# A change to a kernel

A Trainium2 kernel in raw Bass. Each change is traced through the code before it is run; then its result is given, and at the end why.

## The inputs

From the reference program:

~~~python
D_MODEL = 1024
BATCH = 1
SEQ = 512
DEPTH = 2
GRID_W = 64
CTX_LEN = 256
N_MIXERS = 3
DN_ALPHA = (2 * DEPTH) ** 0.25
DN_BETA = (8 * DEPTH) ** -0.25
LN_EPS = 1e-5
RK_HEAD = 64
RK_HEADS = D_MODEL // RK_HEAD
RK_DECAY_LORA = 64
RK_ICLR_LORA = 64
RK_GATE_LORA = 128
RK_DECAY_SCALE = math.exp(-0.5)
RK_GN_EPS = 64e-5
POOL_WINDOWS = (2, 4, 8, 16)
POOL_GROUP = D_MODEL // len(POOL_WINDOWS)
GDN_HEAD = 128
GDN_HEADS = D_MODEL // GDN_HEAD
GDN_CONV = 4
GDN_CHUNK = 64
GDN_NORM_EPS = 1e-6
GDN_IN = 4 * D_MODEL + 4 * GDN_HEADS
D_FF = 2816
N_EXPERTS = 8
TOP_K = 2
D_FF_EXPERT = 1408
N_RWKV_LAYERS = len(range(0, DEPTH, N_MIXERS))
N_POOL_LAYERS = len(range(1, DEPTH, N_MIXERS))
N_GDN_LAYERS = len(range(2, DEPTH, N_MIXERS))
N_DENSE_LAYERS = len(range(0, DEPTH, 2))
N_MOE_LAYERS = len(range(1, DEPTH, 2))
DEPTH_2 = 1
HEAD_DIM = 64
MIX_WIDTH = D_MODEL
WIDTH_A = MIX_WIDTH // 2
WIDTH_B = MIX_WIDTH - WIDTH_A
N_HEADS_A = WIDTH_A // HEAD_DIM
CONV_WIDTH = 3
def setup_inputs(seed=0):
    out = dict(first_inputs(seed))
    for name, value in second_inputs(seed + 1).items():
        if name != "x":
            out[name + "_2"] = value
    return out
def setup_inputs(seed=0):
    import zlib
    import numpy as np
    out = dict(_drawn_inputs(seed))
    spreads = {}
    factors = {'ctx': 5.675,
     'c_ctx': 5.844,
     'rk_w1': 3.408,
     'rk_w2': 3.507,
     'rk_k_k': 6.218,
     'rk_lnx_g': 3.09,
     'rk_lnx_b': 8.0,
     'moe_router_b': 5.662,
     'norm1_g_2': 3.198,
     'q_norm_a_2': 8.0,
     'k_norm_a_2': 8.0,
     'q_norm_b_2': 8.0,
     'k_norm_b_2': 8.0,
     'lambda_q1_2': 3.799,
     'lambda_k1_2': 3.555,
     'lambda_q2_2': 4.277,
     'lambda_k2_2': 3.64,
     'conv_b_2': 5.056}
    for name, (base, spread) in spreads.items():
        noise = np.random.default_rng([zlib.crc32(name.encode()), seed]).standard_normal(out[name].shape)
        drawn = base * np.exp(spread * noise) if base else spread * noise
        out[name] = jnp.asarray(drawn.astype(out[name].dtype))
    for name, factor in factors.items():
        out[name] = (out[name] * factor).astype(out[name].dtype)
    return out
~~~

## The kernel

This version passes the check below. Parts that the changes do not touch are left out, as marked.

~~~python
from contextlib import ExitStack
import numpy as np
from concourse import mybir
from concourse.bass import AP, IndirectOffsetOnAxis, ds
F32 = mybir.dt.float32
I32 = mybir.dt.int32
F32R = mybir.dt.float32r
ALU = mybir.AluOpType
ACT = mybir.ActivationFunctionType
AX = mybir.AxisListType.X
P = 128
D = 1024
KT = D // P
SEQ = 512
CTX = 256
TOK = CTX + SEQ
HALF = TOK // 2
BANK = 512
FF = 2816
FT = FF // P
NE = 8
FE = 1408
ET = FE // P
TT = SEQ // P
ITEMS = 2 * SEQ // P + NE - 1
HCOL, YCOL = 176, 256
ALPHA = float((2 * 2) ** 0.25)
# ... lines 28 to 36 left out
SLOTS = 3
# ... lines 38 to 41 left out
COLS = {}
# ... lines 43 to 49 left out
CONST = {}
# ... lines 51 to 57 left out
class Marks:
    def __init__(self, sem, names, first=0):
        self.sem, self.names, self.next, self.first = sem, list(names), 0, first
        assert len(set(self.names)) == len(self.names)
    def at(self, name, it=0):
# ... lines 63 to 71 left out
class Ring:
    def __init__(self, nc, ctx):
        self.all = ctx.enter_context(nc.sbuf_tensor("w_ring", [P, SLOTS * SLOT], F32))
        self.buf = [self.all[:, s * SLOT:(s + 1) * SLOT] for s in range(SLOTS)]
        self.loaded = [ctx.enter_context(nc.semaphore(f"w_loaded{s}")) for s in range(SLOTS)]
        self.used = [ctx.enter_context(nc.semaphore(f"w_used{s}")) for s in range(SLOTS)]
        self.drained = [ctx.enter_context(nc.semaphore(f"ps_drained{s}")) for s in range(SLOTS)]
        self.rounded = [ctx.enter_context(nc.semaphore(f"w_rounded{s}")) for s in range(SLOTS)]
        self.split = [ctx.enter_context(nc.semaphore(f"w_split{s}")) for s in range(SLOTS)]
        self.splits = [0] * SLOTS
        self.fills = [0] * SLOTS
        self.drains = [0] * SLOTS
    def used_at(self, s, k):
        return self.fills[s] + k + 2
    def drained_at(self, s, k):
        return self.drains[s] + k + 2
    def end(self, n, drains_per_chunk=1):
        for s in range(SLOTS):
            k = n // SLOTS + (s < n % SLOTS)
            self.fills[s] += k
            self.drains[s] += k * drains_per_chunk
class Split:
    def __init__(self, nc, ctx, ring, name, width):
        self.nc, self.ring, self.width = nc, ring, width
        hi, lo = (ctx.enter_context(nc.sbuf_tensor(f"sb_{q}_{name}", [P, SLOTS, width], F32R)) for q in ("hi", "lo"))
        self.hi, self.lo = ([t[:, s, :] for s in range(SLOTS)] for t in (hi, lo))
    def leading(self, act, s, trip):
        act.wait_ge(self.ring.loaded[s], (self.ring.fills[s] + trip + 1) * 16)
        self.nc.scalar.activation(self.hi[s], self.ring.buf[s][:, 0:self.width], ACT.Copy).then_inc(
            self.ring.rounded[s], 1)
    def rest(self, dve, s, trip):
        dve.wait_ge(self.ring.rounded[s], self.ring.splits[s] + trip + 1)
        w = self.ring.buf[s][:, 0:self.width]
        self.nc.vector.tensor_tensor(self.lo[s], w, self.hi[s].bitcast(F32), ALU.subtract).then_inc(self.ring.split[s], 1)
    def project(self, pe, ps, n, m_tiles, k_tiles, hi, lo):
        ring = self.ring
        def body(s, trip, c):
            pe.wait_ge(ring.split[s], ring.splits[s] + trip + 1)
            pe.wait_ge(ring.drained[s], ring.drained_at(s, trip - 1))
            for m in range(m_tiles):
                out = ps[:, 2 * s + m, :]
                for k in range(k_tiles):
                    at = (k * m_tiles + m) * P
                    w_hi = self.hi[s][:, at:at + P]
                    w_lo = self.lo[s][:, at:at + P]
                    pe.matmul(out, w_hi, lo(k), start=(k == 0), stop=False)
                    pe.matmul(out, w_lo, hi(k), start=False, stop=False)
                    last = pe.matmul(out, w_hi, hi(k), start=False, stop=(k == k_tiles - 1))
            last.then_inc(ring.used[s], 1)
        over_chunks(pe, n, body)
    def end(self, n):
# ... lines 123 to 128 stand in the diff
def over_chunks(eng, n, body):
    trips = n // SLOTS
    if trips:
        with eng.Fori(0, trips) as i:
            for s in range(SLOTS):
                body(s, i, i * SLOTS + s)
    for s in range(n % SLOTS):
        body(s, trips, trips * SLOTS + s)
def load_chunks(sp, ring, src, n, width):
    def body(s, trip, c):
        sp.wait_ge(ring.used[s], ring.used_at(s, trip - 1))
        sp.dma_start(ring.buf[s][:, 0:width], src[ds(c, 1), :, :].rearrange("a p n -> (a p) n")).then_inc(
            ring.loaded[s], 16)
    over_chunks(sp, n, body)
def project(pe, ring, ps, n, m_tiles, k_tiles, moving, width=BANK, between=None):
    def body(s, trip, c):
        pe.wait_ge(ring.loaded[s], (ring.fills[s] + trip + 1) * 16)
        pe.wait_ge(ring.drained[s], ring.drained_at(s, trip - 1))
        for m in range(m_tiles):
            for k in range(k_tiles):
                at = (k * m_tiles + m) * P
                last = pe.matmul(ps[:, 2 * s + m, 0:width], ring.buf[s][:, at:at + P], moving(k),
                                 start=(k == 0), stop=(k == k_tiles - 1))
        last.then_inc(ring.used[s], 1)
    over_chunks(pe, n, body)
class Kernel:
    def __init__(self, nc, A):
        self.nc, self.A = nc, A
        self.ctx = ExitStack()
        self.held = []
    def sb(self, ctx, name, *shape):
# ... lines 160 to 165 stand in the diff
        sem = self.nc.alloc_semaphore(name=name)
        self.held.append(sem)
        return sem
    def give_back(self):
        self.nc.clear_and_free_semaphores(self.held)
        self.nc.all_engine_barrier()
        self.held = []
    def col(self, name, i=0, n=1):
        a = COLS[name][0] + i
        return self.par[:, a:a + n]
# ... lines 176 to 178 left out
    def build(self):
        nc = self.nc
        with self.ctx:
            ctx = self.ctx
# ... lines 183 to 185 left out
            self.mod = self.sb(ctx, "mod", 3, 48, 2)
            self.tiny = self.sb(ctx, "tiny", 8)
            self.cs = self.sb(ctx, "c_silu", 3, KT, 2)
            self.ps = ctx.enter_context(nc.psum_tensor("ps", [P, 8, BANK], F32))
# ... lines 190 to 193 left out
            self.s_hi, self.s_lo, self.parted = self.sem("parts_leading"), self.sem("parts_rest"), 0
# ... lines 195 to 220 left out
    def opening(self, h, xx, xk, xv, xr, TW, TA, TG, s_wr):
        nc, A, ring, ps, mod = self.nc, self.A, self.ring, self.ps, self.mod
        S, V, G = nc.scalar, nc.vector, nc.gpsimd
# ... lines 224 to 238 left out
        with ExitStack() as st:
# ... lines 240 to 243 left out
            AW = [h[:, :, :].rearrange("p k n -> p (k n)")[:, i * 2048:(i + 1) * 2048] for i in range(3)]
# ... lines 245 to 462 left out
        nc, A, ring, ps = self.nc, self.A, self.ring, self.ps
        V, S, G = nc.vector, nc.scalar, nc.gpsimd
# ... lines 465 to 670 left out
                            pool.wait_ge(f_pe.sem, f_pe.at("norm", p))
# ... lines 672 to 934 left out
                                act.wait_ge(f_pool.sem, f_pool.at("A", p - 1))
# ... lines 936 to 1104 left out
    def residual(self, name, src, n, m_tiles, k_tiles, moving, layer, gate, alpha, load_x=None, parts=False):
        with ExitStack() as st:
            split = None
            if parts:
                split = Split(self.nc, st, self.ring, name, m_tiles * k_tiles * P)
                split.whole = [moving(k) for k in range(k_tiles)]
                split.x_hi, split.x_lo = (st.enter_context(self.nc.sbuf_tensor(f"sb_{name}_{q}", [P, k_tiles, SEQ], F32R))
# ... lines 1112 to 1119 left out
        nc, ring, ps, X = self.nc, self.ring, self.ps, self.X
        T = X if alpha is None else self.T
        V = nc.vector
        width = m_tiles * k_tiles * P
# ... lines 1124 to 1127 left out
            def _(sp):
                if load_x is not None:
                    sp.dma_start(X[:, :, :], load_x).then_inc(s_x, 16)
                load_chunks(sp, ring, src, n, width)
            @block.tensor
            def _(pe):
                if split:
                    pe.wait_ge(self.s_lo, self.parted + k_tiles)
                    split.project(pe, ps, n, m_tiles, k_tiles, lambda k: split.x_hi[:, k, :], lambda k: split.x_lo[:, k, :])
                else:
                    project(pe, ring, ps, n, m_tiles, k_tiles, moving)
# ... lines 1139 to 1175 left out
        H = self.H
# ... lines 1177 to 1183 left out
    def norm(self, name, src, gamma, beta, layer, scale, shift, center=True):
        nc, ps, X, H, mod = self.nc, self.ps, self.X, self.H, self.mod
        V, S = nc.vector, nc.scalar
# ... lines 1187 to 1192 left out
        with ExitStack() as st:
            SQ, R = self.sb(st, name + "sq", KT, SEQ), self.sb(st, name + "r", SEQ)
            gs = self.sb(st, name + "gs", KT)
            with nc.Block() as block:
# ... lines 1197 to 1207 left out
                def _(act):
# ... lines 1209 to 1215 left out
                    if center:
                        for k in tiles:
                            act.wait_ge(dve_m.sem, dve_m.at(f"n{k}"))
                            S.activation(X[:, k, :], src[:, k, :], ACT.Identity, bias=beta[:, k:k + 1],
                                         scale=gamma[:, k:k + 1]).then_inc(*act_m.did(f"x{k}"))
                @block.vector
                def _(dve):
                    if center:
                        dve.wait_ge(pe_m.sem, pe_m.at("mean"))
                        for k in tiles:
                            V.tensor_tensor(src[:, k, :], src[:, k, :], ps[:, 6, :], ALU.subtract).then_inc(
                                *dve_m.did(f"c{k}"))
                    else:
                        V.tensor_tensor(gs[:, :], gamma, mod[:, layer, scale:scale + KT, 0], ALU.mult).then_inc(
# ... lines 1230 to 1236 left out
                    for k in tiles:
# ... lines 1238 to 1241 left out
                        V.tensor_scalar(H[:, k, :], X[:, k, :] if center else H[:, k, :],
                                        mod[:, layer, scale + k, 0:1] if center else gs[:, k:k + 1],
                                        mod[:, layer, shift + k, 0:1], ALU.mult, ALU.add).then_inc(*dve_m.did(f"h{k}"))
    def rwkv_out(self):
        self.residual("wo", self.A["w_o"], 4, 2, KT, lambda k: self.B0[:, k, :], 0, 16, ALPHA, load_x=self.A["xT"], parts=True)
        self.norm("ln00", self.T, self.col("lng", 0, 8), self.col("lnb", 0, 8), 0, 32, 24)
    def ffn(self):
        nc, A, ring, ps, H, X, mod = self.nc, self.A, self.ring, self.ps, self.H, self.X, self.mod
        S, V = nc.scalar, nc.vector
        silu_m = [self.sem(f"ffn_silu{s}") for s in range(SLOTS)]
        s_zero = self.sem("rows_zeroed")
        s_aw = [self.sem(f"ada_later_in{i}") for i in range(2)]
        s_ada, s_asum, s_mod, s_scaled = (self.sem(f"ffn_{q}") for q in ("ada_scaled", "ada_summed", "ada_added", "x_scaled"))
        NB, UP = 24, 16
# ... lines 1256 to 1262 stand in the diff
                    if j:
                        sp.wait_ge(s_ada, KT * (j - 1) + 4 * half + 4)
                    sp.dma_start(AW[half], A["w_ada"][NB + 2 * j + half]).then_inc(s_aw[half], 16)
            def ada_scale(dve, j):
                if j >= 2:
                    dve.wait_ge(s_asum, j - 1)
                for kt in range(KT):
                    if kt % 4 == 0:
                        dve.wait_ge(s_aw[kt // 4], 16 * (j + 1))
                    w, scale = AW[kt // 4][:, kt % 4 * BANK:kt % 4 * BANK + BANK], self.cs[:, 1 + j // 12, kt, 0:1]
                    if kt == 0:
                        V.tensor_scalar(ACC[:, j % 2, :], w, scale, None, ALU.mult).then_inc(s_ada, 1)
                    else:
                        dve.wait_ge(s_ada, KT * j + kt)
                        V.scalar_tensor_tensor(out=ACC[:, j % 2, :], in0=w, scalar=scale, in1=ACC[:, j % 2, :], op0=ALU.mult,
                                               op1=ALU.add).then_inc(s_ada, 1)
            def ada_sum(pe, j):
# ... lines 1280 to 1282 left out
                for n in range(4):
                    last = pe.matmul(ps[:, 6 + j % 2, 2 * n:2 * n + 2], ACC[:, j % 2, n * P:(n + 1) * P], self.con("ones", 0, 2),
                                     start=True, stop=True)
                last.then_inc(s_asum, 1)
            def ada_add(dve, j):
                layer, at = 1 + j // 12, 4 * (j % 12)
# ... lines 1289 to 1307 stand in the diff
                        pool.dma_start(self.A["x_rows"][ds(i * P, P), :], self.A["zeros"][:, 0:D]).then_inc(s_zero, 16)
                    with pool.Fori(NE, ITEMS) as i:
                        pool.dma_start(self.A["y_rows"][ds(i * P, P), :], self.A["zeros"][:, 0:D]).then_inc(s_zero, 16)
                    pool.wait_ge(s_zero, 16 * (ITEMS + 2 + ITEMS - NE))
# ... lines 1312 to 1395 stand in the diff
        R, WIDE = SEQ // GRID_W, GRID_W + 2 * PADW
        s_w, s_pe, s_a, s_g = (self.sem(f"pool_{q}") for q in ("w", "done", "scaled", "gate"))
        dve_m = self.marks("pool_dve", ["zero", "pad", "s2", "s4", "s8", "s16", "mean0", "mean1", "mean2", "mean3", "pooled", "gps"])
        Q = self.B0
        with ExitStack() as st:
            pads = [self.sb(st, f"pad{i}", KT, R, WIDE) for i in range(2)]
            gps = self.sb(st, "gps", KT)
            with nc.Block() as block:
                @block.sync
                def _(sp):
                    sp.dma_start(ring.buf[0][:, 0:2048], self.A["w_pool"]).then_inc(s_w, 16)
                @block.scalar
                def _(act):
                    nc.scalar.activation(T[:, :, :], X[:, :, :], ACT.Copy, scale=ALPHA).then_inc(s_a, 1)
# ... lines 1410 to 1421 left out
                def _(dve):
# ... lines 1423 to 1433 left out
                    for i, (lo, back, ahead) in enumerate(((1, 1, 0), (2, 1, 1), (4, 2, 2), (8, 4, 4))):
                        a, b = pads[i % 2], pads[(i + 1) % 2]
                        hi = WIDE - ahead - (0, 1, 2, 4)[i]
# ... lines 1437 to 1474 left out
        nc, A, ps, H = self.nc, self.A, self.ps, self.H
        V, S = nc.vector, nc.scalar
# ... lines 1477 to 1493 left out
            before, steps = self.sb(st, "before", P), self.sb(st, "steps", 4 + ITEMS)
# ... lines 1495 to 1499 left out
                def _(sp):
                    sp.dma_start(rw[:, :], A["w_router"]).then_inc(s_w, 16)
                    sp.dma_start(rb[:, :], A["router_b"].broadcast_to([P, NE])).then_inc(s_w, 16)
                    sp.dma_start(low[:, :], A["tie_mask"].broadcast_to([P, NE * NE])).then_inc(s_w, 16)
                    sp.dma_start(before[:, :], A["before"]).then_inc(s_w, 16)
                    sp.dma_start(steps[:, :], A["steps"].broadcast_to([P, 4 + ITEMS])).then_inc(s_w, 16)
# ... lines 1506 to 1603 left out
                    V.tensor_tensor(end[:, :], start[:, :], nt[:, :], ALU.add).then_inc(*dve_m.did("end"))
# ... lines 1605 to 1639 left out
    def experts(self):
        nc, A, ring, ps = self.nc, self.A, self.ring, self.ps
        V, S = nc.vector, nc.scalar
        UP, DOWN = FE // HCOL, D // YCOL
# ... lines 1644 to 1648 left out
        RAW = 2 * SLOTS
        loaded = [self.sem(f"moe_w_loaded{r}") for r in range(RAW)]
# ... lines 1651 to 1663 left out
        with ExitStack() as st:
            def parted(name, *shape):
                return (st.enter_context(nc.sbuf_tensor(f"sb_{name}_{q}", [P, *shape], F32R)) for q in ("hi", "lo"))
            XI = self.sb(st, "x_in", D)
            G, HR = self.sb(st, "esilu", 2, HCOL), self.sb(st, "hid_rows", FE)
# ... lines 1669 to 1760 left out
                    def leading(c, i):
                        s, at = slot_at(c, i)
                        r, n = raw_at(c, i)
                        act.wait_ge(loaded[r], (n + 1) * 16)
                        S.activation(WH[:, s, :], raw[r], ACT.Copy).then_inc(rounded[s], 1)
# ... lines 1766 to 1805 left out
                    def rest(c, i, between=None):
                        s, at = slot_at(c, i)
                        dve.wait_ge(rounded[s], at + 1)
                        if between is not None:
                            rest_of(c, i, slice(0, SLOT // 2))
                            between()
                        rest_of(c, i, slice(SLOT // 2 if between is not None else 0, SLOT)).then_inc(parts[s], 1)
# ... lines 1813 to 1862 left out
        nc, A, ps, T, X = self.nc, self.A, self.ps, self.T, self.X
        V, S = nc.vector, nc.scalar
# ... lines 1865 to 1870 left out
            def _(pool):
                for t in range(TT):
                    for c, buf in enumerate((YA, YB)):
                        nc.gpsimd.indirect_dma_start(
                            self.token_rows(buf, t), None, A["y_rows"],
                            IndirectOffsetOnAxis(ap=self.row_at[:, t, c:c + 1], axis=0)).then_inc(s_in[t], 16)
            @block.scalar
            def _(act):
                S.activation(T[:, :, :], X[:, :, :], ACT.Copy, scale=ALPHA).then_inc(s_t, 1)
            @block.tensor
            def _(pe):
                for t in range(TT):
                    pe.wait_ge(dve_m.sem, dve_m.at(f"b{t}"))
                    for m in range(KT):
                        last = pe.transpose(ps[:, m, t * P:(t + 1) * P], YA[:, 2 * t + m // 4, (m % 4) * P:(m % 4 + 1) * P],
                                            self.con("id"))
                        if t == TT - 1:
                            last.then_inc(s_pe, 1)
# ... lines 1889 to 1903 left out
        nc, A, ring, ps, X, T, H, mod = self.nc, self.A, self.ring, self.ps, self.X, self.T, self.H, self.mod
        V, S = nc.vector, nc.scalar
# ... lines 1906 to 1919 left out
            def _(act):
                self.nc.scalar.activation(self.X[:, :, :], self.T[:, :, :], ACT.Copy).then_inc(s, 1)
    def qkv(self, QK, VV, lam):
        nc, A, ring, ps, H = self.nc, self.A, self.ring, self.ps, self.H
        V, S = nc.vector, nc.scalar
# ... lines 1925 to 1935 left out
                def _(sp):
                    sp.dma_start(tab[0:33, :], A["bias_table"]).then_inc(s_b[0], 16)
                    sp.dma_start(oh[0:33, :], A["bucket_onehot"]).then_inc(s_b[0], 16)
                    load_chunks(sp, ring, A["w_qk"], 8, 2 * KT * P)
                    sp.wait_ge(s_b[2], 2)
                    sp.dma_start(A["bias_rows"], row[0:12, :]).then_inc(s_b[3], 16)
                    sp.wait_ge(s_b[3], 16)
# ... lines 1943 to 1960 left out
                    def body(s, trip, c):
                        act.wait_ge(ring.used[s], ring.used_at(s, trip))
                        S.activation(QK[:, ds(2 * c, 2), :], ps[:, 2 * s:2 * s + 2, :], ACT.Copy).then_inc(ring.drained[s], 1)
# ... lines 1964 to 1976 left out
                def _(sp):
                    load_chunks(sp, ring, A["w_v"], NV, 4 * BANK)
                    sp.dma_start(sums[:, :, :], A["head_sums"]).then_inc(s_sel, 16)
                    sp.dma_start(spread[0:32, :, :], A["head_spread"]).then_inc(s_sel, 16)
# ... lines 1981 to 2029 left out
    def heads(self, QK, VV, lam, O):
        nc, ps = self.nc, self.ps
        V, S, G = nc.vector, nc.scalar, nc.gpsimd
        GW = SEQ + (TT - 1) * P
        units = [(t, kind, q) for t in range(TT) for kind in (1, 0) for q in range(TT)]
        U, HUGE = len(units), 3.0e38
        LAG_TURN, LAG_PV, LAG_SUM = 2, 3, 5
# ... lines 2037 to 2039 left out
        steps = range(U + LAG_SUM + 4)
# ... lines 2041 to 2060 left out
        with ExitStack() as st:
# ... lines 2062 to 2073 left out
            with nc.Block() as block:
                @block.sync
                def _(sp):
                    for t in range(TT):
                        if t >= 2:
                            sp.wait_ge(dve_m.sem, dve_m.at(f"b{last_of(t - 2, 0)}.1"))
                        for i, head in ((2, t + 8), (0, 2 * t), (1, 2 * t + 1)):
                            sp.dma_start(GT2[t % 2][:, i, :], self.toeplitz(head, GW)).then_inc(s_g[t % 2], 16)
# ... lines 2082 to 2155 left out
                def _(act):
                    for n in steps:
                        (t, kind, q), (t2, kind2, q2), (t3, kind3, q3) = due(n, 0), due(n, LAG_TURN), due(n, LAG_PV)
                        if t is not None:
                            if n >= 3:
                                act.wait_ge(pe_m.sem, pe_m.at(f"t{n - 3}"))
                            for h in range(2):
                                act.wait_ge(dve_m.sem, dve_m.at(f"b{n}.{h}"))
                                S.activation(PR[:, 2 * (n % 3) + h, :], SC[:, 2 * (n % 2) + h, :], ACT.Exp, bias=low[:, n, h:h + 1],
                                             scale=-1.0, accum_out=sums[:, n, h:h + 1]).then_inc(*act_m.did(f"e{n}.{h}"))
# ... lines 2166 to 2180 left out
                        if (kind5, q5) == (1, 3):
                            act.wait_ge(pe_m.sem, pe_m.at(f"sub{t5}"))
                            S.activation(R[:, :], ps[:, OUTB, :], ACT.Sqrt, bias=self.tiny[:, 2:3], scale=1.0 / P).then_inc(
                                *act_m.did(f"root{t5}"))
                @block.vector
                def _(dve):
# ... lines 2187 to 2196 left out
                    for n in steps:
# ... lines 2198 to 2227 left out
                        if (kind7, q7) == (1, 3):
# ... lines 2229 to 2231 left out
                            dve.wait_ge(dve_m.sem, dve_m.at(f"obn{t7}"))
                            V.tensor_scalar(O[:, t7 + 4, :], ON[:, 0, :], self.col("sub"), 1.0 - LAMBDA_INIT, ALU.mult,
                                            ALU.mult).then_inc(*dve_m.did(f"obg{t7}"))
    def toeplitz(self, head, width):
        a = self.A["bias_rows"]
# ... lines 2237 to 2243 stand in the diff
        cv = [self.sem(f"conv{s}") for s in range(SLOTS)]
        hid = [self.sem(f"conv_hid{s}") for s in range(SLOTS)]
# ... lines 2246 to 2274 stand in the diff
                        pool.sem_inc(q, 1)
# ... lines 2276 to 2302 stand in the diff
                        for n, tap in enumerate((0, 2)):
                            dve.wait_ge(cv[s], trip * 6 + 2 * n + 3)
                            for m in range(2):
# ... lines 2306 to 2323 stand in the diff
        m // width, P, (k // P) * width)
def _cols(v):
    return np.asarray(v).reshape(-1, P).T
def _constants():
    c = np.zeros((P, NCONST), np.float32)
    def put(name, a):
        lo, hi = CONST[name]
        c[:, lo:hi] = a.reshape(P, hi - lo)
# ... lines 2332 to 2354 left out
def _layout(z):
    g = {k: np.asarray(v) for k, v in z.items()}
    par = np.zeros((P, NCOL), np.float32)
    def put(name, a):
        lo, hi = COLS[name]
# ... lines 2360 to 2389 left out
    def side(x, y):
# ... lines 2391 to 2404 left out
    up = np.stack([g["moe_w1"][0], g["moe_w3"][0]], 2).reshape(NE, KT, P, 2, FE // HCOL, HCOL)
# ... lines 2406 to 2420 left out
    up = g["w_up_2"][0]
# ... lines 2422 to 2446 left out
    A = {n: nc.dram_tensor(n, a.shape, mybir.dt.from_np(a.dtype), kind="ExternalInput").ap()
         for n, a in arrays.items()}
# ... lines 2449 to 2454 left out
~~~

## The check

Each version is built for the chip and then run in the instruction-level simulator with its race detector on. The run must end, and the outputs must be finite and agree with the reference within bounds. A version can fail by a data race, a semaphore race, a deadlock, NaN or inf, wrong values, a read of memory that it has not written, or a refusal by the build. The simulator fills memory that was never written with NaN and refuses most reads of bytes that still belong to an earlier tile.

## Change 1, to the kernel above

~~~diff
--- before.py
+++ after.py
@@ -123,6 +123,72 @@
         for s in range(SLOTS):
             self.ring.splits[s] += n // SLOTS + (s < n % SLOTS)
         self.ring.end(n)
+class Stream:
+    UP, DOWN, EARLY, HALF = FT, KT, 9, FT // 2
+    def __init__(self, kernel, ctx, name):
+        self.nc, self.ring, self.name = kernel.nc, kernel.ring, name
+        self.hi, self.lo = ([ctx.enter_context(self.nc.sbuf_tensor(f"sb_{q}_{name}{i}", [P, 2 * KT * P], F32R)) for i in range(2)]
+                            for q in ("hi", "lo"))
+        self.w_hi, self.w_lo, self.half, self.x_hi, self.x_lo = (
+            kernel.sem(f"{name}_{q}") for q in ("weights_leading", "weights_rest", "half_used", "hidden_leading", "hidden_rest"))
+    def where(self, item):
+        if item < self.UP:
+            return item, 0, 2 * KT * P
+        return self.UP + (item - self.UP) // 2, (item - self.UP) % 2 * self.HALF * P, self.HALF * P
+    def chunk_used(self, eng, n):
+        eng.wait_ge(self.ring.used[n % SLOTS], self.ring.used_at(n % SLOTS, n // SLOTS))
+    def leading(self, act, item):
+        n, at, width = self.where(item)
+        before = item - 2
+        if 0 <= before:
+            if before >= self.UP and (before - self.UP) % 2 == 0:
+                act.wait_ge(self.half, (before - self.UP) // 2 + 1)
+            else:
+                self.chunk_used(act, self.where(before)[0])
+        act.wait_ge(self.ring.loaded[n % SLOTS], (self.ring.fills[n % SLOTS] + n // SLOTS + 1) * 16)
+        self.nc.scalar.activation(self.hi[item % 2][:, 0:width], self.ring.buf[n % SLOTS][:, at:at + width], ACT.Copy).then_inc(
+            self.w_hi, 1)
+    def rest(self, dve, item):
+        n, at, width = self.where(item)
+        dve.wait_ge(self.w_hi, item + 1)
+        self.nc.vector.tensor_tensor(self.lo[item % 2][:, 0:width], self.ring.buf[n % SLOTS][:, at:at + width],
+                                     self.hi[item % 2][:, 0:width].bitcast(F32), ALU.subtract).then_inc(self.w_lo, 1)
+    def up(self, pe, ps, n, hi, lo):
+        ring, s, w_hi, w_lo = self.ring, n % SLOTS, self.hi[n % 2], self.lo[n % 2]
+        pe.wait_ge(self.w_lo, n + 1)
+        pe.wait_ge(ring.drained[s], ring.drained_at(s, n // SLOTS - 1))
+        for m in range(2):
+            out = ps[:, 2 * s + m, :]
+            for k in range(KT):
+                at = (2 * k + m) * P
+                pe.matmul(out, w_hi[:, at:at + P], lo(k), start=(k == 0), stop=False)
+                pe.matmul(out, w_lo[:, at:at + P], hi(k), start=False, stop=False)
+                last = pe.matmul(out, w_hi[:, at:at + P], hi(k), start=False, stop=(k == KT - 1))
+        last.then_inc(ring.used[s], 1)
+    def down(self, pe, ps, c, hi, lo):
+        ring, n = self.ring, self.UP + c
+        s = n % SLOTS
+        out = ps[:, 2 * s, :]
+        pe.wait_ge(ring.drained[s], ring.drained_at(s, n // SLOTS - 1))
+        for b in range(2):
+            item = self.UP + 2 * c + b
+            w_hi, w_lo = self.hi[item % 2], self.lo[item % 2]
+            pe.wait_ge(self.w_lo, item + 1)
+            for i in range(self.HALF):
+                k, at = b * self.HALF + i, i * P
+                if c == 0:
+                    pe.wait_ge(self.x_lo, k + 1)
+                pe.matmul(out, w_hi[:, at:at + P], lo(k), start=(k == 0), stop=False)
+                pe.matmul(out, w_lo[:, at:at + P], hi(k), start=False, stop=False)
+                last = pe.matmul(out, w_hi[:, at:at + P], hi(k), start=False, stop=(k == FT - 1))
+            last.then_inc(*((ring.used[s], 1) if b else (self.half, 1)))
+    def hidden_leading(self, act, k, x, hi):
+        s = k % SLOTS
+        act.wait_ge(self.ring.drained[s], self.ring.drained_at(s, k // SLOTS))
+        self.nc.scalar.activation(hi, x, ACT.Copy).then_inc(self.x_hi, 1)
+    def hidden_rest(self, dve, k, x, lo, hi):
+        dve.wait_ge(self.x_hi, k + 1)
+        self.nc.vector.tensor_tensor(lo, x, hi.bitcast(F32), ALU.subtract).then_inc(self.x_lo, 1)
 def with_next(n, s, trip, c, f):
     if not isinstance(c, int) or c + 1 < n:
         f((s + 1) % SLOTS, trip + (s == SLOTS - 1))
@@ -160,6 +226,10 @@
         return ctx.enter_context(self.nc.sbuf_tensor("sb_" + name, [P, *shape], F32))
     def right(self, ctx, name):
         return ctx.enter_context(self.nc.sbuf_tensor("sb_" + name, [P, KT, SEQ], F32, side="right"))
+    def shared(self, ctx, name, *shape):
+        with self.nc.sbuf_tensor(f"sb_{name}", [P, *shape], F32) as whole:
+            pass
+        return whole, ctx.enter_context(self.nc.sbuf_tensor(f"sb_{name}_rest", [P, *shape], F32R))
     def marks(self, name, names, first=0):
         return Marks(self.sem(name), names, first)
     def sem(self, name):
@@ -1256,7 +1326,8 @@
         def steps(n):
             return [(c % SLOTS, c // SLOTS, c) for c in range(n)]
         with ExitStack() as st:
-            HID, G, ACC = self.sb(st, "hid", FT, SEQ), self.sb(st, "silu", SLOTS, SEQ), self.sb(st, "ada_acc", 2, BANK)
+            HID, REST = self.shared(st, "hid", FT, SEQ)
+            G, ACC = self.sb(st, "silu", SLOTS, SEQ), self.sb(st, "ada_acc", 2, BANK)
             AW = [H[:, 4 * i:4 * i + 4, :].rearrange("p k n -> p (k n)") for i in range(2)]
             def ada_load(sp, j):
                 for half in range(2):
@@ -1289,19 +1360,31 @@
                 dve.wait_ge(s_asum, j + 1)
                 V.tensor_tensor(mod[:, layer, at:at + 4, 0], ps[:, 6 + j % 2, 0:8].rearrange("p (a b) -> p a b", b=2)[:, :, 0],
                                 self.col("adab", 48 * layer + at, 4), ALU.add).then_inc(s_mod, 1)
-            up_split = ExitStack()
-            split = Split(nc, up_split, ring, "ffn_up", 2 * KT * P)
-            HH, HL = (up_split.enter_context(nc.sbuf_tensor(f"sb_ffn_{q}", [P, KT, SEQ], F32R)) for q in ("hh", "hl"))
+            flow = Stream(self, st, "ffn")
+            FEAT = st.enter_context(nc.sbuf_tensor("sb_ffn_features", [P, 2 * KT, SEQ], F32R))
+            EARLY = st.enter_context(nc.sbuf_tensor("sb_ffn_early", [P, flow.EARLY, SEQ], F32R))
+            HH, HL = FEAT[:, 0:KT, :], FEAT[:, KT:2 * KT, :]
+            def hidden_hi(k):
+                return EARLY[:, k, :] if k < flow.EARLY else FEAT[:, k - flow.EARLY, :]
+            def hidden_lo(k):
+                return REST[:, k, :]
+            def whole(k):
+                return HID[:, k, :]
             with nc.Block() as block:
                 @block.sync
                 def _(sp):
-                    for s, trip, c in steps(FT):
+                    for s, trip, c in steps(FT + KT):
                         sp.wait_ge(ring.used[s], ring.used_at(s, trip - 1))
-                        sp.dma_start(ring.buf[s][:, 0:2 * KT * P], A["w_ffn13"][c]).then_inc(ring.loaded[s], 16)
+                        if c < FT:
+                            sp.dma_start(ring.buf[s][:, 0:2 * KT * P], A["w_ffn13"][c]).then_inc(ring.loaded[s], 16)
+                        else:
+                            sp.dma_start(ring.buf[s][:, 0:FT * P], A["w_ffn2"][c - FT]).then_inc(ring.loaded[s], 16)
                         if c == 6:
                             sp.wait_ge(self.s_lo, self.parted + KT)
                         if 6 <= c < 6 + UP:
                             ada_load(sp, c - 6)
+                        if c >= FT:
+                            ada_load(sp, UP + c - FT)
                 @block.gpsimd
                 def _(pool):
                     with pool.Fori(0, ITEMS + 2) as i:
@@ -1312,84 +1395,74 @@
                 @block.tensor
                 def _(pe):
                     pe.wait_ge(self.s_lo, self.parted + KT)
-                    for s, trip, c in steps(FT):
-                        pe.wait_ge(ring.split[s], ring.splits[s] + trip + 1)
-                        pe.wait_ge(ring.drained[s], ring.drained_at(s, trip - 1))
-                        for m in range(2):
-                            out = ps[:, 2 * s + m, :]
-                            for k in range(KT):
-                                at = (2 * k + m) * P
-                                w_hi, w_lo = split.hi[s][:, at:at + P], split.lo[s][:, at:at + P]
-                                pe.matmul(out, w_hi, HL[:, k, :], start=(k == 0), stop=False)
-                                pe.matmul(out, w_lo, HH[:, k, :], start=False, stop=False)
-                                last = pe.matmul(out, w_hi, HH[:, k, :], start=False, stop=(k == KT - 1))
-                        last.then_inc(ring.used[s], 1)
+                    for c in range(FT):
+                        flow.up(pe, ps, c, lambda k: HH[:, k, :], lambda k: HL[:, k, :])
                         if 5 <= c < 5 + UP:
                             ada_sum(pe, c - 5)
-                @block.scalar
-                def _(act):
-                    self.split_features(act, None, HH, HL)
-                    split.leading(act, 0, 0)
-                    for s, trip, c in steps(FT):
-                        with_next(FT, s, trip, c, lambda s1, t1: split.leading(act, s1, t1))
-                        act.wait_ge(ring.used[s], ring.used_at(s, trip))
-                        act.wait_ge(ring.drained[s], ring.drained_at(s, trip - 1))
-                        S.activation(G[:, s, :], ps[:, 2 * s, :], ACT.Silu).then_inc(silu_m[s], 1)
-                @block.vector
-                def _(dve):
-                    self.split_features(None, dve, HH, HL)
-                    split.rest(dve, 0, 0)
-                    for s, trip, c in steps(FT):
-                        with_next(FT, s, trip, c, lambda s1, t1: split.rest(dve, s1, t1))
-                        if 4 <= c < 4 + UP:
-                            ada_scale(dve, c - 4)
-                        dve.wait_ge(silu_m[s], trip + 1)
-                        V.tensor_tensor(HID[:, c, :], G[:, s, :], ps[:, 2 * s + 1, :], ALU.mult).then_inc(ring.drained[s], 1)
-                        if 6 <= c < 6 + UP:
-                            ada_add(dve, c - 6)
-            up_split.close()
-            split.end(FT)
-            self.parted += KT
-            T = self.T = self.right(self.t, "t_again")
-            with nc.Block() as block:
-                @block.sync
-                def _(sp):
-                    for s, trip, c in steps(KT):
-                        sp.wait_ge(ring.used[s], ring.used_at(s, trip - 1))
-                        sp.dma_start(ring.buf[s][:, 0:FT * P], A["w_ffn2"][c]).then_inc(ring.loaded[s], 16)
-                        ada_load(sp, UP + c)
-                @block.tensor
-                def _(pe):
-                    for s, trip, c in steps(KT):
-                        pe.wait_ge(ring.loaded[s], (ring.fills[s] + trip + 1) * 16)
-                        pe.wait_ge(ring.drained[s], ring.drained_at(s, trip - 1))
-                        for k in range(FT):
-                            last = pe.matmul(ps[:, 2 * s, :], ring.buf[s][:, k * P:(k + 1) * P], HID[:, k, :],
-                                             start=(k == 0), stop=(k == FT - 1))
-                        last.then_inc(ring.used[s], 1)
+                    for c in range(KT):
+                        flow.down(pe, ps, c, hidden_hi, hidden_lo)
                         if c:
                             ada_sum(pe, UP + c - 1)
                     ada_sum(pe, NB - 1)
                 @block.scalar
                 def _(act):
-                    S.activation(T[:, :, :], X[:, :, :], ACT.Copy, scale=ALPHA).then_inc(s_scaled, 1)
+                    self.split_features(act, None, HH, HL)
+                    flow.leading(act, 0)
+                    for s, trip, c in steps(FT):
+                        flow.leading(act, c + 1)
+                        if 1 <= c <= flow.EARLY:
+                            flow.hidden_leading(act, c - 1, whole(c - 1), hidden_hi(c - 1))
+                        if c == 12:
+                            S.activation(X[:, :, :], X[:, :, :], ACT.Copy, scale=ALPHA).then_inc(s_scaled, 1)
+                        flow.chunk_used(act, c)
+                        act.wait_ge(ring.drained[s], ring.drained_at(s, trip - 1))
+                        S.activation(G[:, s, :], ps[:, 2 * s, :], ACT.Silu).then_inc(silu_m[s], 1)
+                    for k in range(flow.EARLY, FT):
+                        if k == flow.HALF:
+                            flow.leading(act, FT + 1)
+                        flow.hidden_leading(act, k, whole(k), hidden_hi(k))
+                    for item in range(FT + 2, FT + 2 * KT):
+                        flow.leading(act, item)
                 @block.vector
                 def _(dve):
+                    self.split_features(None, dve, HH, HL)
+                    flow.rest(dve, 0)
+                    for s, trip, c in steps(FT):
+                        flow.rest(dve, c + 1)
+                        if 4 <= c < 4 + UP:
+                            ada_scale(dve, c - 4)
+                        if 2 <= c < flow.EARLY + 2:
+                            flow.hidden_rest(dve, c - 2, whole(c - 2), hidden_lo(c - 2), hidden_hi(c - 2))
+                        dve.wait_ge(silu_m[s], trip + 1)
+                        V.tensor_tensor(whole(c), G[:, s, :], ps[:, 2 * s + 1, :], ALU.mult).then_inc(ring.drained[s], 1)
+                        if 6 <= c < 6 + UP:
+                            ada_add(dve, c - 6)
+                    for k in range(flow.EARLY, FT):
+                        if k == flow.HALF:
+                            flow.rest(dve, FT + 1)
+                        flow.hidden_rest(dve, k, whole(k), hidden_lo(k), hidden_hi(k))
                     dve.wait_ge(s_scaled, 1)
-                    for s, trip, c in steps(KT):
+                    for c in range(KT):
+                        s = (FT + c) % SLOTS
+                        if c + 1 < KT:
+                            flow.rest(dve, FT + 2 * c + 2)
                         ada_scale(dve, UP + c)
                         if c >= 2:
                             ada_add(dve, UP + c - 2)
-                        dve.wait_ge(ring.used[s], ring.used_at(s, trip))
-                        V.scalar_tensor_tensor(out=T[:, c, :], in0=ps[:, 2 * s, :], scalar=mod[:, 0, 40 + c, 0:1], in1=T[:, c, :],
+                        flow.chunk_used(dve, FT + c)
+                        V.scalar_tensor_tensor(out=X[:, c, :], in0=ps[:, 2 * s, :], scalar=mod[:, 0, 40 + c, 0:1], in1=X[:, c, :],
                                                op0=ALU.mult, op1=ALU.add).then_inc(ring.drained[s], 1)
+                        if c + 1 < KT:
+                            flow.rest(dve, FT + 2 * c + 3)
                     for j in (NB - 2, NB - 1):
                         ada_add(dve, j)
                     dve.wait_ge(s_mod, NB)
                     for j in (8, 32):
                         V.tensor_scalar(mod[:, 1:3, j:j + 8, 0], mod[:, 1:3, j:j + 8, 0], 1.0, None, ALU.add)
-            ring.end(KT)
-        self.norm("ln01", self.T, self.col("lng", 8, 8), self.col("lnb", 8, 8), 1, 8, 0)
+            ring.end(FT + KT)
+        self.parted += KT
+        self.T = self.right(self.t, "t_again")
+        self.norm("ln01", X, self.col("lng", 8, 8), self.col("lnb", 8, 8), 1, 8, 0)
     def pool(self):
         nc, ring, ps, X, T, H = self.nc, self.ring, self.ps, self.X, self.T, self.H
         V = nc.vector
@@ -2237,7 +2310,7 @@
         x = a[ds(head, 1), 0:1]
         return AP(x.tensor, x.offset, [(1, P), (1, width)])
     def convffn(self):
-        nc, A, ring, ps, X, T, H = self.nc, self.A, self.ring, self.ps, self.X, self.T, self.H
+        nc, A, ring, ps, X, H, mod = self.nc, self.A, self.ring, self.ps, self.X, self.H, self.mod
         V, S = nc.vector, nc.scalar
         self.norm("rms2", X, self.col("n2g", 0, 8), None, 2, 32, 24, center=False)
         W = 2 * KT * P + 8
@@ -2246,29 +2319,48 @@
         sl = [self.sem(f"conv_silu{s}") for s in range(SLOTS)]
         s_z = self.sem("conv_zero")
         with ExitStack() as st:
-            HH, HL = (st.enter_context(nc.sbuf_tensor(f"sb_conv_{q}", [P, KT, SEQ], F32R)) for q in ("hh", "hl"))
-            with nc.Block() as block:
-                @block.scalar
-                def _(act):
-                    self.split_features(act, None, HH, HL)
-                @block.vector
-                def _(dve):
-                    self.split_features(None, dve, HH, HL)
-            self.h.close()
-            HID = self.sb(st, "chid", FT, SEQ)
+            HID, REST = self.shared(st, "chid", FT, SEQ)
             UP = self.sb(st, "up", SLOTS, 2, SEQ + 2)
             CV, PC = self.sb(st, "cv", SLOTS, 2, SEQ), self.sb(st, "convw", FT, 8)
-            s_pc = self.sem("convw_in")
-            up_split = ExitStack()
-            split = Split(nc, up_split, ring, "conv_up", 2 * KT * P)
+            flow = Stream(self, st, "conv")
+            HH = st.enter_context(nc.sbuf_tensor("sb_conv_hh", [P, KT, SEQ], F32R))
+            EARLY = st.enter_context(nc.sbuf_tensor("sb_conv_early", [P, flow.EARLY, SEQ], F32R))
+            self.h.close()
+            HL = self.h.enter_context(nc.sbuf_tensor("sb_conv_hl", [P, KT, SEQ], F32R, side="right"))
+            s_pc, s_o = self.sem("convw_in"), [self.sem(f"stored{c}") for c in range(KT)]
+            def hidden_hi(k):
+                if k < flow.EARLY:
+                    return EARLY[:, k, :]
+                k -= flow.EARLY
+                return HH[:, k, :] if k < KT else HL[:, k - KT, :]
+            def hidden_lo(k):
+                return REST[:, k, :]
+            def whole(k):
+                return HID[:, k, :]
             with nc.Block() as block:
                 @block.sync
                 def _(sp):
                     sp.dma_start(PC[:, :, :], A["conv_cols"]).then_inc(s_pc, 16)
-                    load_chunks(sp, ring, A["w_up"], FT, 2 * KT * P)
+                    for n in range(FT + KT):
+                        s, trip = n % SLOTS, n // SLOTS
+                        sp.wait_ge(ring.used[s], ring.used_at(s, trip - 1))
+                        if n < FT:
+                            sp.dma_start(ring.buf[s][:, 0:2 * KT * P], A["w_up"][n]).then_inc(ring.loaded[s], 16)
+                        else:
+                            sp.dma_start(ring.buf[s][:, 0:FT * P], A["w_down"][n - FT]).then_inc(ring.loaded[s], 16)
+                    for c in range(KT):
+                        s, trip = (FT + c) % SLOTS, (FT + c) // SLOTS
+                        sp.wait_ge(ring.drained[s], ring.drained_at(s, trip))
+                        sp.dma_start(A["out"][:, c, :], X[:, c, :]).then_inc(s_o[c], 16)
+                    for c in range(KT):
+                        sp.wait_ge(s_o[c], 16)
                 @block.tensor
                 def _(pe):
-                    split.project(pe, ps, FT, 2, KT, lambda k: HH[:, k, :], lambda k: HL[:, k, :])
+                    pe.wait_ge(self.s_lo, self.parted + KT)
+                    for c in range(FT):
+                        flow.up(pe, ps, c, lambda k: HH[:, k, :], lambda k: HL[:, k, :])
+                    for c in range(KT):
+                        flow.down(pe, ps, c, hidden_hi, hidden_lo)
                 @block.gpsimd
                 def _(pool):
                     for q in (*cv, *hid):
@@ -2276,27 +2368,42 @@
                     nc.gpsimd.memset(UP[:, :, :, :], 0.0).then_inc(s_z, 1)
                 @block.scalar
                 def _(act):
-                    split.leading(act, 0, 0)
+                    self.split_features(act, None, HH, HL)
+                    flow.leading(act, 0)
                     act.wait_ge(s_z, 1)
-                    def body(s, trip, c):
-                        with_next(FT, s, trip, c, lambda s1, t1: split.leading(act, s1, t1))
-                        act.wait_ge(ring.used[s], ring.used_at(s, trip))
+                    for c in range(FT):
+                        s, trip = c % SLOTS, c // SLOTS
+                        flow.leading(act, c + 1)
+                        flow.chunk_used(act, c)
                         act.wait_ge(cv[s], trip * 6 + 1)
                         S.activation(UP[:, s, :, 1:SEQ + 1], ps[:, 2 * s:2 * s + 2, :], ACT.Copy).then_inc(
                             ring.drained[s], 1)
                         act.wait_ge(cv[s], trip * 6 + 7)
                         S.activation(CV[:, s, 1, :], CV[:, s, 1, :], ACT.Silu).then_inc(sl[s], 1)
-                    over_chunks(act, FT, body)
+                        if 1 <= c <= flow.EARLY:
+                            act.wait_ge(hid[(c - 1) % SLOTS], (c - 1) // SLOTS + 2)
+                            S.activation(hidden_hi(c - 1), whole(c - 1), ACT.Copy).then_inc(flow.x_hi, 1)
+                    for k in range(flow.EARLY, FT):
+                        if k == flow.HALF:
+                            flow.leading(act, FT + 1)
+                        act.wait_ge(hid[k % SLOTS], k // SLOTS + 2)
+                        S.activation(hidden_hi(k), whole(k), ACT.Copy).then_inc(flow.x_hi, 1)
+                    for item in range(FT + 2, FT + 2 * KT):
+                        flow.leading(act, item)
                 @block.vector
                 def _(dve):
-                    split.rest(dve, 0, 0)
+                    self.split_features(None, dve, HH, HL)
+                    flow.rest(dve, 0)
                     dve.wait_ge(s_pc, 16)
-                    def body(s, trip, c):
-                        with_next(FT, s, trip, c, lambda s1, t1: split.rest(dve, s1, t1))
+                    for c in range(FT):
+                        s, trip = c % SLOTS, c // SLOTS
+                        flow.rest(dve, c + 1)
+                        if 2 <= c < flow.EARLY + 2:
+                            flow.hidden_rest(dve, c - 2, whole(c - 2), hidden_lo(c - 2), hidden_hi(c - 2))
                         dve.wait_ge(ring.drained[s], ring.drained_at(s, trip))
                         dve.wait_ge(hid[s], trip + 1)
                         def w(i):
-                            return PC[:, ds(c, 1), i:i + 1].rearrange("p a b -> p (a b)")
+                            return PC[:, c, i:i + 1]
                         for m in range(2):
                             V.tensor_scalar(CV[:, s, m, :], UP[:, s, m, 1:SEQ + 1], w(4 * m + 1), w(4 * m + 3), ALU.mult,
                                             ALU.add).then_inc(cv[s], 1)
@@ -2306,18 +2413,20 @@
                                 V.scalar_tensor_tensor(out=CV[:, s, m, :], in0=UP[:, s, m, tap:tap + SEQ], scalar=w(4 * m + tap),
                                                        in1=CV[:, s, m, :], op0=ALU.mult, op1=ALU.add).then_inc(cv[s], 1)
                         dve.wait_ge(sl[s], trip + 1)
-                        V.tensor_tensor(HID[:, ds(c, 1), :].rearrange("p a n -> p (a n)"), CV[:, s, 0, :], CV[:, s, 1, :],
-                                        ALU.mult).then_inc(hid[s], 1)
-                    over_chunks(dve, FT, body)
-            up_split.close()
-            split.end(FT)
-            self.residual("down", A["w_down"], KT, 1, FT, lambda k: HID[:, k, :], 2, 40, None)
-        s_o = self.sem("stored")
-        with nc.Block() as block:
-            @block.sync
-            def _(sp):
-                sp.dma_start(A["out"], X[:, :, :]).then_inc(s_o, 16)
-                sp.wait_ge(s_o, 16)
+                        V.tensor_tensor(whole(c), CV[:, s, 0, :], CV[:, s, 1, :], ALU.mult).then_inc(hid[s], 1)
+                    for k in range(flow.EARLY, FT):
+                        if k == flow.HALF:
+                            flow.rest(dve, FT + 1)
+                        flow.hidden_rest(dve, k, whole(k), hidden_lo(k), hidden_hi(k))
+                    for c in range(KT):
+                        s = (FT + c) % SLOTS
+                        if c + 1 < KT:
+                            flow.rest(dve, FT + 2 * c + 2)
+                        flow.chunk_used(dve, FT + c)
+                        V.scalar_tensor_tensor(out=X[:, c, :], in0=ps[:, 2 * s, :], scalar=mod[:, 2, 40 + c, 0:1], in1=X[:, c, :],
+                                               op0=ALU.mult, op1=ALU.add).then_inc(ring.drained[s], 1)
+                        if c + 1 < KT:
+                            flow.rest(dve, FT + 2 * c + 3)
 def _blocks(w, width, dtype=np.float32):
     k, m = w.shape
     return np.ascontiguousarray(w.reshape(k // P, P, m // width, width).transpose(2, 1, 0, 3)).reshape(
~~~

### Trace

1. The diff, hunk by hunk.
- New class `Stream`: `hi[2]`, `lo[2]` of 2048 F32R, five semaphores, items 0..21 (up) and 22..37 (halves of down chunks).
- `shared`: allocates `whole` as F32, frees it, then allocates `_rest` as F32R with the same shape.
- ffn buffers: `HID`/`REST` by `shared`, `FEAT` (16 rows) and `EARLY` (9 rows) replace `Split`, `HH` and `HL`.
- ffn blocks: the up and down blocks merge; X replaces T as accumulator; `ring.end(FT + KT)`; norm reads X.
- convffn: the same streaming; `HL` is placed on the right after `self.h.close()`; output goes out as eight DMAs.
- convffn also drops the `down` residual and unpacks `mod`.

2. `where`. Item 22 gives chunk 22, at 0, width 11*128 = 1408. Item 23 gives chunk 22, at 1408. Item 37 gives chunk 29, at 1408, ending at 2816 = `FT * P`, as wide as the DMA. Up items are 2048 wide and fill `hi[i]`. The shapes agree.

3. Can `leading` overwrite a part that PE still reads? `leading(c+1)` has `before = c-1` and waits `chunk_used(c-1)`, that is `used[s] >= fills + (c-1)//3 + 2`, incremented by the last matmul of that chunk. Item 23: before is 21, an up chunk. Item 24: before is 22, so it waits `half >= 1`, from b = 0 of c = 0. Item 25: before is 23, chunk 22 used. Item 37: before is 35, chunk 28 used. `rest(item)` waits `w_hi >= item+1`, so `lo` inherits the order. Every reuse is covered.

4. Can the ring DMA overwrite a chunk before ACT and DVE have parted it? The load of chunk 25 waits for chunk 22's `used`, which PE raises only in b = 1, after `w_lo >= 24`. Both halves are parted by then.

5. ffn up loop, c = 0. ACT: `leading(1)`, `used` of 0, Silu. DVE: `rest(1)`, silu wait, product into `HID[0]`, drained. At c = 2, ACT does `hidden_leading(1)`, which needs DVE's product of trip 1; DVE does `hidden_rest(0)`, which needs `x_hi >= 1` from ACT's trip 1. DVE's c = 2 needs `leading(3)`, the first act of ACT's trip 2. At c = 9 ACT makes hidden 8; at c = 10 DVE does hidden_rest(8). The ranges give 0..8 on both engines, and no wait points forward.

6. Late features. k = 9..21 goes to `FEAT[0..12]`, which held HH and part of HL. Does PE still read those? ACT ends its loop with `flow.chunk_used(act, 21)`, satisfied by the last matmul of the last up chunk; matmuls complete in program order according to the Trainium skill's TensorE page. ACT's writes follow, and PE's next reads wait `x_lo >= k + 1`.

7. In-place rest: `REST[k] = HID[k] - hi(k)`. `HID[k]` is also read by ACT's copy, but `hidden_rest` waits `x_hi >= k+1`. DVE reading its own earlier product passes through drained (DVE), ACT's wait and x_hi, so completion is ordered; the skill warns that DVE queue order alone would not do this. The instruction is `tensor_tensor`, which has no two-port mode, and source and destination coincide element by element. This relies on both tensors sharing an address: the first is freed just before an equal-sized request on the same side. The F32R name is what DVE writes and PE reads.

8. PE down, c = 0: `w_lo >= 23` comes from `rest(22)` in DVE's trip 21. For b = 1 it needs `rest(23)`, issued at k == 11, whose `leading(23)` is issued by ACT at k == 11 also. PE needs x_lo 1..11 first, and none depends on PE beyond chunk 21. For c >= 1, item 22+2c is parted at the top of DVE trip c-1, after `half >= c`, and item 23+2c at its end. At c = 7 both guards stop; item 37 came at c = 6 (22+12+3). ACT's range ends at 37. Counts match.

9. Could the ada work close a cycle? SP trip 22+c loads chunk 22+c before `ada_load(16+c)`, whose last wait is scale 15+c, done in DVE trip c-1 (trip 19 of the up loop when c = 0). DVE trip c needs chunk 23+c for `rest(24+2c)`, hence SP past trip 22+c: satisfied. `ada_scale(16+c)` waits `s_asum >= 15+c`, meaning sum 14+c, issued after down(c-1), whose items are parted. Sums: 0..15, then 16..22, then 23. Adds: 0..15, 16..21, then 22 and 23. Each occurs once. The waits inside `ada_sum` are left out, and its order against scale and add is kept.

10. PSUM. Chunk 22 writes bank 2; `drained_at(1, 6)` requires chunk 19's drain, after both Silu and product. Down chunk 25 waits for DVE's drain of 22. Banks 6 and 7 remain for ada. No bank is read and written together. The first matmul of each output starts at k = 0 only; the second half starts at k = 11 and accumulates.

11. X in place. ACT scales X at c == 12 and raises `s_scaled`; DVE waits before its first accumulation. Features come from H, so X has no other printed user in the block. The result is ALPHA*X + gate*down, as before. In norm with src = X, DVE subtracts the mean in X, ACT rewrites X[k] after `n{k}`, and H reads X afterwards. No printed line needs the unnormalised X later. T is allocated again before the pool phase, which writes it first.

12. Ring totals: chunks 0..29 give 10 fills and 10 drains per slot, and `ring.end(30)` adds 10 each. `Stream` leaves `ring.rounded` and `ring.split` alone, so unchanged `splits` is right. `parted += KT` remains.

13. conv. H is freed before `split_features` reads it, and `HL` takes equal bytes on the right. Does anything destroy H first? DVE writes HL; the body of `split_features` is left out, but its leading/rest semaphores must order each HL row after HH's. PE waits `s_lo >= parted + KT`. Nothing else is allocated on the right between.

14. conv loops. `hid` starts at 1 by the pool's `sem_inc`, so chunk k gives k//3+2, which is what ACT waits for. ACT trip c copies hidden c-1 after Silu(c); DVE trip c+1 uses it. Trip 21 is followed by k = 9..21 in HH rows 0..7 and HL rows 0..4, after `chunk_used(21)`. Drains are ACT's for up and DVE's for down: on slot 1 chunk 19 is ACT's and 22 is DVE's, ordered through PE's drained wait and then `used`.

15. conv output. X[c] accumulates with `mod[:, 2, 40+c]`, the gate of the old residual. SP waits drained of 22+c, then stores; each store has its own semaphore, waited to 16, the full count the DMA page requires.

16. Space. ffn old: 55296 + 49152 + 32768 = 137216 bytes; new: 45056+6144+4096+32768+32768+18432 = 139264, so 2048 more. conv new: 45056+12336+12288+704+32768+16384+18432 = 137968, with H's bytes still held; the old peak was 152304 without H, and 137968+16384 = 154352, again 2048 more. The persistent widths are left out, so the total cannot be formed. Growth is small.

17. The weighing. No fault was met. The riskiest new access is ACT's write of `FEAT[k-9]` over HH and HL, closed by `flow.chunk_used(act, c)` at c = 21. What remains is the 2 KiB of growth and the use of freed handles (`whole`, H), which rests on equal placement. The forecast is a pass.

Verdict before the run: it passes the check (chance of passing: 82 in 100).

### Result

The version passed the check. It also gave the right result on a Trainium2 chip.

## Why change 1 passed

A near version deadlocked:

~~~text
DeadlockException: Deadlock detected!
simulate(): machine quiescent with 17 timeline(s) still parked — deadlock:
  core 0 I-26716: parked on SemWait { wait: SyncWait { sync_type: semaphore, id: 104, ant_name: Some("w_used1"), wait_mode: sem_ge_imm, wait_value: Some(26), wait_reg: None }, receive_overhead_ns: 0 }
  core 0 I-28076: parked on SemWait { wait: SyncWait { sync_type: semaphore, id: 107, ant_name: Some("ps_drained1"), wait_mode: sem_ge_imm, wait_value: Some(24), wait_reg: None }, receive_overhead_ns: 12 }
[cut]
~~~

From that version to this one:

~~~diff
--- before.py
+++ after.py
@@ -2329,5 +2329,4 @@
             HL = self.h.enter_context(nc.sbuf_tensor("sb_conv_hl", [P, KT, SEQ], F32R, side="right"))
             s_pc, s_o = self.sem("convw_in"), [self.sem(f"stored{c}") for c in range(KT)]
-            s_out = self.sem("out_summed")
             def hidden_hi(k):
                 if k < flow.EARLY:
@@ -2351,5 +2350,6 @@
                             sp.dma_start(ring.buf[s][:, 0:FT * P], A["w_down"][n - FT]).then_inc(ring.loaded[s], 16)
                     for c in range(KT):
-                        sp.wait_ge(s_out, c + 1)
+                        s, trip = (FT + c) % SLOTS, (FT + c) // SLOTS
+                        sp.wait_ge(ring.drained[s], ring.drained_at(s, trip))
                         sp.dma_start(A["out"][:, c, :], X[:, c, :]).then_inc(s_o[c], 16)
                     for c in range(KT):
@@ -2425,5 +2425,5 @@
                         flow.chunk_used(dve, FT + c)
                         V.scalar_tensor_tensor(out=X[:, c, :], in0=ps[:, 2 * s, :], scalar=mod[:, 2, 40 + c, 0:1], in1=X[:, c, :],
-                                               op0=ALU.mult, op1=ALU.add).then_inc(s_out, 1)
+                                               op0=ALU.mult, op1=ALU.add).then_inc(ring.drained[s], 1)
                         if c + 1 < KT:
                             flow.rest(dve, FT + 2 * c + 3)
~~~

The down phase reuses the PSUM banks, and `down` opens with `pe.wait_ge(ring.drained[s], ring.drained_at(s, n // SLOTS - 1))`. For c = 0, 1, 2 (chunks 22, 23, 24) that wait is for chunks 19, 20, 21, which ACT drains with its copy into `UP`. From c = 3 it needs a down chunk, first chunk 22, which only DVE reads out. The line that keeps this right is the accumulation into `X[:, c, :]` ending in `.then_inc(ring.drained[s], 1)`.

The near version raised `s_out` there instead. SP's stores waited on `s_out`, but PE waits on `ring.drained`. Chunk 25 sits in slot 1 with n // 3 = 8, so it waits `drained_at(1, 7)` = drains + 9. The message's `ps_drained1` wait of 24 fits that with 15 earlier drains. PE then never raises `used` for chunk 25. The `w_used1` wait of 26 fits `used_at(1, 8)` with 16 earlier fills, which is SP's wait before its load of chunk 28. DVE's `chunk_used` of chunk 25 has the same value, but DVE parks before it in `rest` of item 30, because ACT's `leading` of item 30 waits for `half` to reach 4.

The deciding rule comes from the code: each drain wait needs one increment per chunk on that slot. The same semaphore also serves SP's store, which waits `drained_at(s, trip)` for its own chunk.

The trace in hindsight. The forecast was right. Steps 10 and 14 decided it: chunk 25 waits for DVE's drain of 22, and slot 1 passes from ACT's drain of 19 to DVE's of 22.

Step 9 is false in "issued after down(c-1)" at the first two trips. Sum 14 is issued in up trip 19 and sum 15 in up trip 20, since `if c:` skips the sum after down(0). Both come earlier, so no cycle follows.

Step 7 assumed equal placement of `whole` and `_rest`, step 13 the order inside `split_features`, step 9 the waits inside `ada_sum`, and step 16 could form no total. The pass settles the space and build doubts, and shows no fault from the others in this run; the right result on the chip agrees.

To carry over. When a phase is merged into a stream that reuses PSUM slots, check that each chunk's last consumer of a slot, including the final accumulation, raises the same semaphore on which the producer waits. Test the first chunk whose predecessor belongs to the new consumer.
